# A change to a kernel

A Trainium2 kernel in Tile. Each change is traced through the code before it is run; then its result is given, and at the end why.

## The inputs

From the reference program:

~~~python
D_MODEL = 1024
BATCH = 1
SEQ = 512
DEPTH = 2
N_META = 16
CHUNK = 64
SUB = 16
RET_HEADS = 4
RET_DK = 128
RET_DV = 128
GLA_HEADS = 4
GLA_DK = 64
GLA_DV = 128
GLA_GATE_RANK = 16
GLA_TAU = 16.0
D_FF = 2816
CONV_W = 3
ROPE_BASE = 10000.0
EPS = 1e-6
RET_QK = RET_HEADS * RET_DK
RET_V = RET_HEADS * RET_DV
GLA_QK = GLA_HEADS * GLA_DK
GLA_V = GLA_HEADS * GLA_DV
D_MIX = RET_V + GLA_V
IN_SPLITS = (RET_QK, RET_QK, RET_V, RET_V, GLA_QK, GLA_QK, GLA_V, GLA_V, GLA_GATE_RANK)
IN_WIDTH = 2 * RET_QK + 2 * RET_V + 2 * GLA_QK + 2 * GLA_V + GLA_GATE_RANK
kernel_name = "hybrid_retention_gla_convffn"
_drawn_inputs = setup_inputs
def setup_inputs(seed: int = 0) -> dict:
    key = jax.random.key(seed)
    ks = jax.random.split(key, 18)
    nrm = lambda k, shape, s: jax.random.normal(k, shape, jnp.float32) * s
    gain = lambda k, shape: 1.0 + 0.02 * jax.random.normal(k, shape, jnp.float32)
    return {
        "x": nrm(ks[0], (BATCH, SEQ, D_MODEL), 1.0),
        "meta_tokens": nrm(ks[1], (N_META, D_MODEL), 1.0),
        "pre_mix_norm": gain(ks[2], (DEPTH, D_MODEL)),
        "w_in": nrm(ks[3], (DEPTH, D_MODEL, IN_WIDTH), D_MODEL ** -0.5),
        "gla_gate_w2": nrm(ks[4], (DEPTH, GLA_GATE_RANK, GLA_QK), GLA_GATE_RANK ** -0.5),
        "gla_gate_b": nrm(ks[5], (DEPTH, GLA_QK), 0.1),
        "ret_norm_w": gain(ks[6], (DEPTH, RET_V)),
        "gla_norm_w": gain(ks[7], (DEPTH, GLA_V)),
        "w_out": nrm(ks[8], (DEPTH, D_MIX, D_MODEL), D_MIX ** -0.5),
        "post_mix_norm": gain(ks[9], (DEPTH, D_MODEL)),
        "pre_ffn_norm": gain(ks[10], (DEPTH, D_MODEL)),
        "ffn_up": nrm(ks[11], (DEPTH, D_MODEL, 2 * D_FF), D_MODEL ** -0.5),
        "ffn_conv_w": nrm(ks[12], (DEPTH, CONV_W, 2 * D_FF), CONV_W ** -0.5),
        "ffn_conv_b": nrm(ks[13], (DEPTH, 2 * D_FF), 0.02),
        "ffn_down": nrm(ks[14], (DEPTH, D_FF, D_MODEL), D_FF ** -0.5),
        "post_ffn_norm": gain(ks[15], (DEPTH, D_MODEL)),
    }
def setup_inputs(seed=0):
    import zlib
    import numpy as np
    out = dict(_drawn_inputs(seed))
    spreads = {}
    factors = {'ret_norm_w': 2.885, 'gla_norm_w': 3.08, 'post_ffn_norm': 2.822}
    for name, (base, spread) in spreads.items():
        noise = np.random.default_rng([zlib.crc32(name.encode()), seed]).standard_normal(out[name].shape)
        drawn = base * np.exp(spread * noise) if base else spread * noise
        out[name] = __import__('jax').numpy.asarray(drawn.astype(out[name].dtype))
    for name, factor in factors.items():
        out[name] = (out[name] * factor).astype(out[name].dtype)
    return out
~~~

## The kernel

This version passes the check below. Parts that the changes do not touch are left out, as marked.

~~~python
import math
from contextlib import ExitStack
import concourse.bass as bass
import concourse.tile as tile
from concourse import mybir
from concourse._compat import with_exitstack
F16 = mybir.dt.float16
F32 = mybir.dt.float32
U8 = mybir.dt.uint8
AF = mybir.ActivationFunctionType
ALU = mybir.AluOpType
P = 128
NMETA = 16
SEQ = 512
L = NMETA + SEQ
D = 1024
KD = D // P
DEPTH = 2
INW = 3600
DFF = 2816
KF = DFF // P
NH = 4
EPS = 1e-6
TAU = 16.0
ROPE_BASE = 10000.0
CHUNKS = [(0, 128), (128, 128), (256, 128), (384, 128), (512, 16)]
SPLIT = 256
LEVELS = [1, 2, 4, 8, 16, 32, 64]
WX = [400, 272, 144, 16]
SX = 8.0
SW = 128.0
SA = 8.0
# ... lines 33 to 80 stand in the diff
        for _ in range(n):
            i = 0
            while i < len(self.bg):
                try:
                    if next(self.bg[i]) is None:
                        break
# ... lines 87 to 92 stand in the diff
    def g(self, shape, dt=F32, name="g"):
        return self.gen.tile(shape, dt, tag="g", name=name)
    def sm(self, shape, name, dt=F32, bufs=None):
        return self.small.tile(shape, dt, tag=name, name=name, **({"bufs": bufs} if bufs else {}))
    def mm(self, shape, name="mm"):
        return self.pmm.tile(shape, F32, tag="mm", name=name)
    def mx(self, shape, name="mx"):
        return self.pmx.tile(shape, F32, tag="mx", name=name)
# ... lines 101 to 131 stand in the diff
        self.sinT = c.tile([P, L], F32, name="sinT")
        self.dtab = c.tile([P, NH, L], F32, name="dtab")
        self.mask = c.tile([P, len(LEVELS), 64], U8, name="mask")
# ... lines 135 to 143 stand in the diff
        r = self.sm([P, 8], "rs_r")
        nc.vector.tensor_scalar(out=t[:w, :n], in0=ss, scalar1=scale, scalar2=eps, op0=ALU.mult, op1=ALU.add)
        nc.gpsimd.tensor_tensor(out=r[:w, :n], in0=t[:w, :n], in1=self.mhalf[:w, :n], op=ALU.pow)
        return r
# ... lines 148 to 154 stand in the diff
        w = n // nk
        st = self.mx([P, 8], "nst")
# ... lines 157 to 168 stand in the diff
            nc.scalar.activation(acc[:, :n], src, AF.Square)
        else:
            sq = self.sm([P, 272], "sq", bufs=3)
# ... lines 172 to 181 stand in the diff
            nc.vector.scalar_tensor_tensor(out=t[:, :n], in0=m[k][:, n0:n1], scalar=self.par[:, rpost + k : rpost + k + 1],
# ... lines 183 to 215 stand in the diff
                nc.sync.dma_start(xt[:NMETA, :], a["meta_tokens"])
# ... lines 217 to 241 stand in the diff
            for k in range(KD):
                if k % 4 == 0:
                    yield
                pt = self.mx([P, 272], "pth")
                for t in range(t0, t1):
                    c0, w = CHUNKS[t]
                    nc.tensor.transpose(pt[:, c0 - n0 : c0 - n0 + w], self.xs[t][:w, k * P : (k + 1) * P], self.ident[:w, :w])
                nc.scalar.activation(self.h[:, k, n0:n1], pt[:, : n1 - n0], AF.Copy)
    def plan(self):
        a = self.a
        self.blocks, self.key = [], {}
# ... lines 253 to 290 stand in the diff
        self.product(ps, [(u, k) for k in range(KD)], self.xh, n0, n1, m=m)
        evac(ps[:m, : n1 - n0], n0, n1)
    def vt_evac(self, vt):
        return lambda ps, n0, n1: self.nc.scalar.activation(vt[:, n0:n1], ps, AF.Copy, scale=IXW)
    def v_natural(self, vt):
        nc = self.nc
        vn = self.g([P, 4, P], F32, "vn")
        vnt = self.sm([16, P], "vnt", bufs=6)
        pt = self.mx([P, 4, P], "ptv")
        pt2 = self.mx([P, P], "ptv2")
        for j in range(4):
            nc.tensor.transpose(pt[:, j, :], vt[:, j * P : (j + 1) * P], self.ident)
        nc.tensor.transpose(pt2[:16, :], vt[:, 512:528], self.ident)
        nc.scalar.activation(vn, pt, AF.Copy)
        nc.scalar.activation(vnt, pt2[:16, :], AF.Copy)
        return lambda j: vn[:, j, :] if j < 4 else vnt
    def head_out(self, blocks, vn, wcol, gate, slot, ret):
        nc = self.nc
        o = self.mx([P, 4, P], "o")
        o2 = self.mx([P, P], "o2")
        for i in range(5):
            wi = CHUNKS[i][1]
            dst = o[:, i, :] if i < 4 else o2[:wi, :]
            for j in range(i + 1):
                wj = CHUNKS[j][1]
                nc.tensor.matmul(dst, blocks(j, i)[:wj], vn(j), start=j == 0, stop=j == i)
        yield
        mv = self.sm([P, 5, 2], "mv")
        nc.gpsimd.memset(mv[:, 4, :], 1.0)
        for i in range(5):
            wi = CHUNKS[i][1]
            src = o[:, i, :] if i < 4 else o2[:wi, :]
            st = self.sm([P, 6], "bst", bufs=8)
            nc.vector.bn_stats(out=st[:wi], in_=src)
            nc.vector.bn_aggr(out=mv[:wi, i, :], in_=st[:wi])
        if ret:
            r = self.rstd(mv[:, :, 1], 5, 1.0, EPS)
        else:
            q = self.sm([P, 5], "ms")
            nc.vector.tensor_tensor(out=q, in0=mv[:, :, 0], in1=mv[:, :, 0], op=ALU.mult)
            nc.vector.tensor_tensor(out=q, in0=q, in1=mv[:, :, 1], op=ALU.add)
            r = self.rstd(q, 5, 1.0, EPS * 64.0)
        yield
        on = self.g([P, 4, P], F32, "on")
        ont = self.sm([16, P], "ont", bufs=8)
        onv = lambda i: on[:, i, :] if i < 4 else ont
        for i in range(5):
            wi = CHUNKS[i][1]
            src = o[:, i, :] if i < 4 else o2[:wi, :]
            if ret:
                nc.vector.tensor_scalar(out=onv(i), in0=src, scalar1=mv[:wi, i, 0:1], scalar2=r[:wi, i : i + 1],
                                        op0=ALU.subtract, op1=ALU.mult)
            else:
                nc.vector.tensor_scalar(out=onv(i), in0=src, scalar1=r[:wi, i : i + 1], scalar2=None, op0=ALU.mult)
        while gate[0] is None:
            yield "waits"
        merged = self.merged[slot] = self.g([P, 2, L], F16, "merged")
        for t0, t1, n0, n1 in [(0, 2, 0, SPLIT), (2, 5, SPLIT, L)]:
            yield
            pt = self.mx([P, 272], "pto")
            for t in range(t0, t1):
                c0, w = CHUNKS[t]
                nc.tensor.transpose(pt[:, c0 - n0 : c0 - n0 + w], onv(t), self.ident[:w, :w])
            t = self.sm([P, 272], "tmp")
            n = n1 - n0
            nc.vector.scalar_tensor_tensor(out=t[:, :n], in0=pt[:, :n], scalar=self.par[:, wcol : wcol + 1], in1=gate[0][:, n0:n1],
                                           op0=ALU.mult, op1=ALU.mult)
            self.split(merged, t[:, :n], n0, n1)
    def rope(self, ps, dst, n0, n1):
        nc = self.nc
        n = n1 - n0
        b = self.sm([P, 272], "tmp")
        nc.vector.tensor_tensor(out=dst[:, n0:n1], in0=ps, in1=self.cosT[:, n0:n1], op=ALU.mult)
        nc.vector.tensor_tensor(out=b[0:64, :n], in0=ps[64:128], in1=self.sinT[64:128, n0:n1], op=ALU.mult)
        nc.vector.tensor_tensor(out=b[64:128, :n], in0=ps[0:64], in1=self.sinT[0:64, n0:n1], op=ALU.mult)
        nc.gpsimd.tensor_tensor(out=dst[:, n0:n1], in0=dst[:, n0:n1], in1=b[:, :n], op=ALU.add)
    def ret_scores(self, hd, kT, qT, res):
        nc = self.nc
        pa, pb, pc = self.g([P, L], F32, "pa"), self.g([P, 400], F32, "pb"), self.g([P, 432], F32, "pc")
        tiles = [pa, pb, pc[:, 0:272], pc[:, 272:416], pc[:, 416:432]]
        for j in range(5):
            c0, w = CHUNKS[j]
# ... lines 373 to 379 left out
    def gla_decay(self, l, gaT, pr, res):
        nc = self.nc
        col = R_GB + 2 * l + pr
# ... lines 383 to 385 left out
        for n0, n1 in ((0, SPLIT), (SPLIT, L)):
# ... lines 387 to 392 left out
        nc.scalar.activation(e, e, AF.Exp, scale=-1.0)
# ... lines 394 to 397 left out
        nc.scalar.activation(a, nb, AF.Exp, scale=0.25 / TAU)
# ... lines 399 to 401 left out
    def gla_scores(self, kq, a, res):
# ... lines 403 to 419 left out
        tot, toff = a, 0
        for li, lv in enumerate(LEVELS):
# ... lines 422 to 426 left out
            p0, b0, t0, l0 = [list(d) for d in k0.ap]
# ... lines 428 to 430 left out
            t2 = tot[:, : n // lv].rearrange("p (b two) -> p b two", two=2)
            nc.gpsimd.tensor_tensor(out=k0[:, :, 0, :], in0=k0[:, :, 0, :], in1=t2[:, :, 1:2].to_broadcast([P, nb, lv]), op=ALU.mult)
            q1 = v(qT[:, :n])[:, :, 1, :]
            nc.vector.tensor_tensor(out=q1, in0=q1, in1=t2[:, :, 0:1].to_broadcast([P, nb, lv]), op=ALU.mult)
            tn = tots[:, toff : toff + nb]
            toff += nb
            nc.vector.tensor_tensor(out=tn, in0=t2[:, :, 0], in1=t2[:, :, 1], op=ALU.mult)
            tot = tn
            for h in range(2):
                pb = self.mx([P, 512], "lps")
                ps, pst = pb[:, :256].rearrange("p (c t) -> p c t", c=4), pb[:16, 256:264]
                hs = slice(64 * h, 64 * h + 64)
                for c in range(5 if lv <= 8 else 4):
                    c0, w = CHUNKS[c]
                    keys = [x[hs, i, c0 : c0 + w] for i in range(2)]
                    qs = [v(x[hs, i, c0 : c0 + w])[:, :, 1, :] for i in range(2)]
# ... lines 447 to 452 left out
                else:
                    o4 = dg[h].rearrange("p c (b two l) -> p c b two l", two=2, l=lv)[:, :, :, 1, :]
                    m4 = self.mask[:, li, None, :].rearrange("p o (b l) -> p o b l", l=lv).to_broadcast([P, 4, 64 // lv, lv])
                    nc.vector.copy_predicated(o4, m4, ps.rearrange("p c (b l) -> p c b l", l=lv))
                if lv <= 8:
                    o4 = dt[:, h].rearrange("p (b two l) -> p b two l", two=2, l=lv)[:, :, 1, :]
                    m4 = self.mask[:16, li, :8].rearrange("p (b l) -> p b l", l=lv)
                    nc.vector.copy_predicated(o4, m4, pst.rearrange("p (b l) -> p b l", l=lv))
            yield
        kx = self.g([P, 2, 512], F16, "kx")
        self.split(kx, kT[:, :512], 0, 512)
        yield
# ... lines 465 to 469 left out
        for j in (2, 1, 0):
            nc.vector.tensor_scalar(out=qx[j][:, P:], in0=qx[j + 1], scalar1=tot[:, j + 1 : j + 2], scalar2=None, op0=ALU.mult)
        qha, qhb = self.g([P, 2, 400], F16, "qha"), self.g([P, 2, 432], F16, "qhb")
# ... lines 473 to 475 left out
        yield
        xs = []
        for h in range(2):
            hs = slice(64 * h, 64 * h + 64)
            row = []
            for j in range(4):
                ps = self.mx([P, 400], "xps")
# ... lines 483 to 487 left out
                nc.tensor.matmul(ps[:, :wj], k2[1], q2[0], start=False, stop=True)
                if j < 2:
                    xt = self.g([P, 400 if j == 0 else 432], F32, "xsc")
                t = xt[:, :wj] if j < 2 else xt[:, 272:416] if j == 2 else xt[:, 416:432]
                nc.scalar.activation(t, ps[:, :wj], AF.Copy)
                row.append(t)
            xs.append(row)
            yield
        def blocks(h):
            def f(j, i):
                if i == j:
                    return dg[h][:, j, :] if j < 4 else dt[:, h, :]
                b = P * (i - j - 1)
                return xs[h][j][:, b : b + CHUNKS[i][1]]
            return f
        res["sc"] = [blocks(0), blocks(1)]
    def mixer(self, l):
        nc = self.nc
        self.merged = [None] * KD
# ... lines 507 to 516 stand in the diff
                    out[nm, h] = self.g([16, L] if nm == "ga" else [P, L], F32, nm)
                t = out[nm, h]
                if nm in ("rk", "rq"):
                    self.rope(ps, t, n0, n1)
                else:
                    nc.scalar.activation(t[:, n0:n1], ps, AF.Silu if nm in gates_n else AF.Copy, scale=IXW)
            return f
        gates_n = ("gr", "rg")
        kq = [self.gen.tile([P, 2, L], F32, tag="kq", name="kq", bufs=2) for _ in range(2)]
        for pr in range(2):
            out["gk", pr], out["gq", pr] = kq[pr][:, 0, :], kq[pr][:, 1, :]
        def gla(pr):
            res = {}
            yield from self.gla_decay(l, out["ga", 0], pr, res)
            yield from self.gla_scores(kq[pr], res["a"], res)
            for h in range(2):
                hd = 2 * pr + h
                while ("gv", hd) not in vnat:
                    yield "waits"
                yield from self.head_out(res["sc"][h], vnat["gv", hd], R_GLA + 4 * l + hd, gates["gr", hd], 4 + hd, False)
        def ret(hd):
            res = {}
            yield from self.ret_scores(hd, out["rk", hd], out["rq", hd], res)
            while ("rv", hd) not in vnat:
                yield "waits"
            yield from self.head_out(res["sc"], vnat["rv", hd], R_RET + 4 * l + hd, gates["rg", hd], hd, True)
        def vtr(key):
            vnat[key] = self.v_natural(out[key])
            yield
        def done(nm, h):
            if (nm, h) == ("gq", 1):
                self.spawn(gla(0))
                self.spawn(gla(1))
            elif nm in ("gv", "rv"):
                self.bg.insert(0, vtr((nm, h)))
            elif nm == "rq":
# ... lines 553 to 566 stand in the diff
    def out_proj(self, l):
        nc = self.nc
# ... lines 569 to 585 stand in the diff
        lo = 0 if l < DEPTH - 1 else NMETA
        av = []
        us = {}
        def conv(u, c, col):
            ci = lambda i: 88 + (l * 3 + i) * 44 + col
            nc.vector.tensor_scalar(out=c[:, lo:L], in0=u[:, 2 + lo : 2 + L], scalar1=self.cvec[:, ci(2) : ci(2) + 1],
                                    scalar2=self.cvec[:, l * 44 + col : l * 44 + col + 1], op0=ALU.mult, op1=ALU.add)
# ... lines 593 to 634 stand in the diff
        m = [self.g([P, L], F32, "m") for _ in range(KD)]
# ... lines 636 to 656 stand in the diff
        for i in range(2):
# ... lines 658 to 691 stand in the diff
        final(1)
        part(1, (2,))
        final(2)
        part(1, (3,))
        final(3)
    def run(self):
# ... lines 698 to 713 stand in the diff
    Kern(ctx, tc, a).run()
_INS = ["x", "meta_tokens", "pre_mix_norm", "w_in", "gla_gate_w2", "gla_gate_b", "ret_norm_w", "gla_norm_w", "w_out",
        "post_mix_norm", "pre_ffn_norm", "ffn_up", "ffn_conv_w", "ffn_conv_b", "ffn_down", "post_ffn_norm"]
def _constants():
    import numpy as np
    c = {"c_ident": np.eye(P, dtype=np.float32)}
    half = 64
    inv = (ROPE_BASE ** (-(np.arange(half, dtype=np.float32) / np.float32(half)).astype(np.float64))).astype(np.float32)
    ang = (inv[:, None] * np.arange(L, dtype=np.float32)[None, :]).astype(np.float64)
    cos, sin = np.cos(ang) * IXW, np.sin(ang) * IXW
    c["c_cos"] = np.concatenate([cos, cos]).astype(np.float32)
    c["c_sin"] = np.concatenate([sin, -sin]).astype(np.float32)
    diff = np.arange(L)[None, :] - np.arange(P)[:, None]
    dec = np.zeros((P, NH, L))
    for h in range(NH):
        dec[:, h, :] = np.where(diff >= 0, np.exp(np.log(1.0 - 2.0 ** (-5.0 - h)) * np.maximum(diff, 0)), 0.0) * 128 ** -0.5
    c["c_decay"] = dec.reshape(P, NH * L).astype(np.float32)
    s = np.arange(P)[:, None]
    masks = []
    for lv in LEVELS:
        b = np.arange(64)[None, :] // lv
        masks.append((s // (2 * lv) == b) & (s % (2 * lv) < lv))
    c["c_mask"] = np.concatenate(masks, axis=1).astype(np.float32)
    return c
def kernel(**inputs):
    import numpy as np
    import concourse.bacc as bacc
    from concourse.bass_utils import run_bass_kernel_spmd
    nc = bacc.Bacc("TRN2", target_bir_lowering=False, num_devices=1)
    arrays, a = {}, {}
    src = {n: np.ascontiguousarray(inputs[n]) for n in _INS}
    src.update(_constants())
    for n, v in src.items():
        arrays[f"in_{n}"] = v
        a[n] = nc.dram_tensor(f"in_{n}", v.shape, mybir.dt.from_np(v.dtype), kind="ExternalInput").ap()
    a["out"] = nc.dram_tensor("out_0", (1, SEQ, D), F32, kind="ExternalOutput").ap()
# ... lines 750 to 753 left out
~~~

## The check

Each version is built for the chip and then run in the instruction-level simulator with its race detector on. The run must end, and the outputs must be finite and agree with the reference within bounds. A version can fail by a data race, a semaphore race, a deadlock, NaN or inf, wrong values, a read of memory that it has not written, or a refusal by the build. The simulator fills memory that was never written with NaN and refuses most reads of bytes that still belong to an earlier tile. Tile gives a tile its slot at its first write; tiles of one tag take their slots in the order in which the code first writes them, while other ready work may be reordered; a deadlock over slots is found when the kernel is built.

## Change 1, to the kernel above

~~~diff
--- before.py
+++ after.py
@@ -33,48 +33,47 @@
 IXW = 1.0 / (SX * SW)
 IW = 1.0 / SW
 TICK = 2
+STAGES = 5
+UNITS = 12
+SLOTS = 35
+AHEAD = 9
+LEAD = 8
+ULEAD = 4
 IAW = 1.0 / (SA * SW)
 C_RQ, C_RK, C_RV, C_RG, C_GQ, C_GK, C_GV, C_GR, C_GA = 0, 512, 1024, 1536, 2048, 2304, 2560, 3072, 3584
 R_PRE, R_POST, R_PREF, R_POSTF, R_RET, R_GLA, R_GB = 0, 16, 32, 48, 64, 72, 80
 NROW = 84
+TILES = [("ga", 0)] + [(nm, h) for nm, n in (("gk", 2), ("gq", 2), ("gv", 4)) for h in range(n)]
+TILES += [(nm, 2 * i + j) for i in range(2) for nm in ("rk", "rq", "rv") for j in range(2)]
+TILES += [(nm, h) for nm in ("gr", "rg") for h in range(4)]
+KPARTS = ((0, 8), (8, 8), (16, 6))
 class Block:
-    def __init__(self, kern, src, nk, cols, width, tag):
-        self.kern, self.src, self.nk, self.cols, self.width = kern, src, nk, cols, width
-        self.tag = tag
-        self.done = False
+    def __init__(self, kern, src, nk, c0, w):
+        self.kern, self.src, self.nk, self.c0, self.w = kern, src, nk, c0, w
+        self.unit = None
     def fetch(self):
-        if self.done:
+        if self.unit is not None:
             return
-        self.done = True
         nc = self.kern.nc
-        n = sum(w for _, w in self.cols)
-        st = self.kern.stage.tile([P, self.nk * n], F32, tag="stage", name="st")
-        stv = st.rearrange("p (k c) -> p k c", k=self.nk)
-        off = 0
-        for c0, w in self.cols:
-            nc.sync.dma_start(stv[:, :, off : off + w], self.src[:, c0 : c0 + w].rearrange("(k p) c -> p k c", p=P))
-            off += w
-        self.units = []
-        for o in range(0, n, self.width):
-            w = min(self.width, n - o)
-            u = self.kern.wpool.tile([P, 2, self.nk, w], F16, tag="unit", name="unit")
-            s = stv[:, :, o : o + w]
-            nc.scalar.activation(u[:, 0], s, AF.Copy, scale=SW)
-            nc.vector.scalar_tensor_tensor(out=u[:, 1], in0=s, scalar=SW, in1=u[:, 0], op0=ALU.mult, op1=ALU.subtract)
-            self.units.append(u)
+        st = self.kern.stage.tile([P, self.nk, self.w], F32, tag="stage", name="st")
+        nc.sync.dma_start(st, self.src[:, self.c0 : self.c0 + self.w].rearrange("(k p) c -> p k c", p=P))
+        u = self.unit = self.kern.wpool.tile([P, 2, self.nk, self.w], F16, tag="unit", name="unit")
+        nc.scalar.activation(u[:, 0], st, AF.Copy, scale=SW)
+        nc.vector.scalar_tensor_tensor(out=u[:, 1], in0=st, scalar=SW, in1=u[:, 0], op0=ALU.mult, op1=ALU.subtract)
 class Kern:
     def __init__(self, ctx, tc, a):
         self.tc, self.nc, self.a = tc, tc.nc, a
         nc = self.nc
         pool = lambda name, bufs, **kw: ctx.enter_context(tc.tile_pool(name=name, bufs=bufs, **kw))
         self.const = pool("const", 1)
-        self.stage = pool("stage", 2)
-        self.wpool = pool("wpool", 12)
-        self.gen = pool("gen", 36)
+        self.stage = pool("stage", STAGES)
+        self.wpool = pool("wpool", UNITS)
+        self.gen = pool("gen", SLOTS)
         self.small = pool("small", 4)
         self.pmm = pool("pmm", 3, space=bass.MemoryType.PSUM)
         self.pmx = pool("pmx", 5, space=bass.MemoryType.PSUM)
         self.bg = []
+        self.rate = 1
     def spawn(self, gen):
         self.bg.append(gen)
     def tick(self, n=1):
@@ -87,6 +86,11 @@
                     i += 1
                 except StopIteration:
                     self.bg.pop(i)
+    def finish(self, gen):
+        if gen in self.bg:
+            self.bg.remove(gen)
+        for _ in gen:
+            pass
     def drain(self):
         while self.bg:
             self.tick(TICK)
@@ -101,31 +105,43 @@
     def constants(self):
         nc, a, c = self.nc, self.a, self.const
         self.ident = c.tile([P, P], F32, name="ident")
+        self.ones = c.tile([P, P], F32, name="ones")
+        self.mhalf = c.tile([P, 8], F32, name="mhalf")
+        self.par = c.tile([P, NROW], F32, name="par")
+        self.pars = c.tile([P, 48], F32, name="pars")
+        self.cvec = c.tile([P, 4 * 88], F32, name="cvec")
+        nc.gpsimd.memset(self.mhalf, -0.5)
+        nc.gpsimd.memset(self.ones, 1.0)
         nc.sync.dma_start(self.ident, a["c_ident"])
+    def first_gains(self):
+        nc, a = self.nc, self.a
+        r0 = self.g([P, P], F32, "rows")
+        nc.sync.dma_start(r0[:16, :], a["pre_mix_norm"].rearrange("l (t p) -> (l t) p", p=P))
+        pt = self.mx([P, 16], "ptc")
+        nc.tensor.transpose(pt, r0[:16, :], self.ident[:16, :16])
+        nc.vector.tensor_copy(self.par[:, 0:16], pt)
+        nc.vector.tensor_scalar(out=self.pars[:, 0:16], in0=pt, scalar1=SX, scalar2=None, op0=ALU.mult)
+    def gains(self):
+        nc, a = self.nc, self.a
         rows = [self.g([P, P], F32, "rows") for i in range(5)]
-        r0 = rows[0]
-        for nm, off in (("pre_mix_norm", R_PRE), ("post_mix_norm", R_POST), ("pre_ffn_norm", R_PREF), ("post_ffn_norm", R_POSTF),
+        for nm, off in (("post_mix_norm", R_POST), ("pre_ffn_norm", R_PREF), ("post_ffn_norm", R_POSTF),
                         ("ret_norm_w", R_RET), ("gla_norm_w", R_GLA), ("gla_gate_b", R_GB)):
             n = 2 * a[nm].shape[1] // P
-            nc.scalar.dma_start(r0[off : off + n, :], a[nm].rearrange("l (t p) -> (l t) p", p=P))
-        nc.scalar.dma_start(rows[1][:88, :], a["ffn_conv_b"].rearrange("l (t p) -> (l t) p", p=P))
+            nc.sync.dma_start(rows[0][off - 16 : off - 16 + n, :], a[nm].rearrange("l (t p) -> (l t) p", p=P))
+        nc.sync.dma_start(rows[1][:88, :], a["ffn_conv_b"].rearrange("l (t p) -> (l t) p", p=P))
         cw = a["ffn_conv_w"].rearrange("l i (t p) -> (l i t) p", p=P)
         for i in range(3):
-            nc.scalar.dma_start(rows[2 + i][:88, :], cw[88 * i : 88 * (i + 1), :])
+            nc.sync.dma_start(rows[2 + i][:88, :], cw[88 * i : 88 * (i + 1), :])
+        yield
         pt = self.mx([P, 512], "ptc")
-        nc.tensor.transpose(pt[:, :NROW], r0[:NROW, :], self.ident[:NROW, :NROW])
+        n = NROW - 16
+        nc.tensor.transpose(pt[:, :n], rows[0][:n, :], self.ident[:n, :n])
         for i in range(4):
             nc.tensor.transpose(pt[:, 96 + 88 * i : 96 + 88 * (i + 1)], rows[1 + i][:88, :], self.ident[:88, :88])
-        self.par = c.tile([P, NROW], F32, name="par")
-        nc.vector.tensor_copy(self.par, pt[:, :NROW])
-        self.cvec = c.tile([P, 4 * 88], F32, name="cvec")
+        nc.vector.tensor_copy(self.par[:, 16:], pt[:, :n])
+        nc.vector.tensor_scalar(out=self.pars[:, 16:], in0=pt[:, :32], scalar1=SX, scalar2=None, op0=ALU.mult)
         nc.vector.tensor_copy(self.cvec, pt[:, 96 : 96 + 352])
-        self.pars = c.tile([P, 48], F32, name="pars")
-        nc.vector.tensor_scalar(out=self.pars, in0=self.par[:, 0:48], scalar1=SX, scalar2=None, op0=ALU.mult)
-        self.ones = c.tile([P, P], F32, name="ones")
-        nc.gpsimd.memset(self.ones, 1.0)
-        self.mhalf = c.tile([P, 8], F32, name="mhalf")
-        nc.gpsimd.memset(self.mhalf, -0.5)
+        yield
     def mixer_constants(self):
         nc, a, c = self.nc, self.a, self.const
         self.cosT = c.tile([P, L], F32, name="cosT")
@@ -135,9 +151,12 @@
         mf = self.g([P, len(LEVELS), 64], F32, "maskf")
         nc.sync.dma_start(mf, a["c_mask"].rearrange("p (l c) -> p l c", l=len(LEVELS)))
         nc.gpsimd.tensor_copy(out=self.mask, in_=mf)
+        yield
         nc.sync.dma_start(self.cosT, a["c_cos"])
         nc.sync.dma_start(self.sinT, a["c_sin"])
+        yield
         nc.sync.dma_start(self.dtab, a["c_decay"].rearrange("p (h t) -> p h t", h=NH))
+        yield
     def rstd(self, ss, n, scale, eps, w=P):
         nc = self.nc
         t = self.sm([P, 8], "rs_t")
@@ -148,7 +167,7 @@
     def split(self, dst, src, n0, n1):
         self.nc.scalar.activation(dst[:, 0, n0:n1], src, AF.Copy)
         self.nc.vector.tensor_tensor(out=dst[:, 1, n0:n1], in0=src, in1=dst[:, 0, n0:n1], op=ALU.subtract)
-    def token_rstd(self, acc, n0, n1):
+    def token_rstd(self, acc, n0, n1, out):
         nc = self.nc
         n = n1 - n0
         nk = next(i for i in range(1, 9) if n % i == 0 and n // i <= P)
@@ -157,12 +176,13 @@
         for i in range(nk):
             nc.tensor.matmul(st[:w, i : i + 1], acc[:, i * w : (i + 1) * w], self.ones[:, :1], start=True, stop=True)
         r = self.rstd(st[:w, :nk], nk, 1.0 / D, EPS, w)
+        yield
         bc = self.mx([P, 272], "nbc")
         for i in range(nk):
             dg = self.sm([P, P], "ndg")
             nc.vector.tensor_scalar(out=dg[:w, :w], in0=self.ident[:w, :w], scalar1=r[:w, i : i + 1], scalar2=None, op0=ALU.mult)
             nc.tensor.matmul(bc[:, i * w : (i + 1) * w], self.ones[:w, :], dg[:w, :w], start=True, stop=True)
-        return bc
+        out.append(bc)
     def sumsq(self, acc, k, src, n, last):
         nc = self.nc
         if k == 0:
@@ -172,10 +192,13 @@
             nc.scalar.activation(sq[:, :n], src, AF.Square)
             eng = nc.vector if last else nc.gpsimd
             eng.tensor_tensor(out=acc[:, :n], in0=acc[:, :n], in1=sq[:, :n], op=ALU.add)
-    def post_norm(self, m, acc, n0, n1, rpost):
+    def norms(self, m, acc, xh, n0, n1, rpost, rpre):
         nc = self.nc
         n = n1 - n0
-        bc = self.token_rstd(acc, n0, n1)
+        yield
+        out = []
+        yield from self.token_rstd(acc, n0, n1, out)
+        bc = out[0]
         acc2 = self.sm([P, 272], "acc", bufs=4)
         for k in range(KD):
             t = self.sm([P, 272], "tmp")
@@ -183,33 +206,33 @@
                                            in1=bc[:, :n], op0=ALU.mult, op1=ALU.mult)
             nc.gpsimd.tensor_tensor(out=self.h[:, k, n0:n1], in0=self.h[:, k, n0:n1], in1=t[:, :n], op=ALU.add)
             self.sumsq(acc2, k, self.h[:, k, n0:n1], n, True)
-        return acc2
-    def pre_norm(self, acc2, xh, n0, n1, rpre):
-        nc = self.nc
-        n = n1 - n0
-        bc = self.token_rstd(acc2, n0, n1)
+            if k in (3, 6):
+                yield
+        yield
+        yield from self.token_rstd(acc2, n0, n1, out)
+        bc = out[1]
         for k in range(KD):
             t = self.sm([P, 272], "tmp")
             nc.vector.scalar_tensor_tensor(out=t[:, :n], in0=self.h[:, k, n0:n1], scalar=self.pars[:, rpre + k : rpre + k + 1],
                                            in1=bc[:, :n], op0=ALU.mult, op1=ALU.mult)
             self.split(xh[k], t[:, :n], n0, n1)
-    def product(self, ps, units, rhs, n0, n1, m=P, first=True, last=True):
+    def product(self, ps, units, rhs, n0, n1, m=P):
         nc = self.nc
         n = n1 - n0
         tot = len(units)
-        for i, (u, k, x) in enumerate(zip(units, range(tot), rhs)):
-            w, kk = u
-            st, sp = first and i == 0, last and i == tot - 1
-            nc.tensor.matmul(ps[:m, :n], w[:, 0, kk, :m], x[:, 0, n0:n1], start=st, stop=False)
+        for i, ((w, kk), x) in enumerate(zip(units, rhs)):
+            nc.tensor.matmul(ps[:m, :n], w[:, 0, kk, :m], x[:, 0, n0:n1], start=i == 0, stop=False)
             nc.tensor.matmul(ps[:m, :n], w[:, 0, kk, :m], x[:, 1, n0:n1], start=False, stop=False)
-            nc.tensor.matmul(ps[:m, :n], w[:, 1, kk, :m], x[:, 0, n0:n1], start=False, stop=sp)
+            nc.tensor.matmul(ps[:m, :n], w[:, 1, kk, :m], x[:, 0, n0:n1], start=False, stop=i == tot - 1)
+            if i % 8 == 7 and i + 1 < tot:
+                self.tick(self.rate)
     def load_x(self):
         nc, a = self.nc, self.a
         self.xh = [self.g([P, 2, L], F16, "xh") for _ in range(KD)]
         self.h = self.const.tile([P, KD, L], F32, name="h")
-        ss = self.const.tile([P, 8], F32, name="ss")
-        nc.vector.memset(ss, 1.0)
-        xs, ys = [], []
+        self.ss = self.const.tile([P, 8], F32, name="ss")
+        nc.vector.memset(self.ss, 1.0)
+        self.xs = []
         for t, (c0, w) in enumerate(CHUNKS):
             xt = self.wpool.tile([P, D], F32, tag="unit", name="xt")
             if t == 0:
@@ -217,25 +240,31 @@
                 nc.sync.dma_start(xt[NMETA:, :], a["x"][0, : P - NMETA, :])
             else:
                 nc.sync.dma_start(xt[:w, :], a["x"][0, c0 - NMETA : c0 - NMETA + w, :])
-            xs.append(xt)
-        for t, (c0, w) in enumerate(CHUNKS):
-            y = self.wpool.tile([P, D], F32, tag="unit", name="yt")
-            nc.scalar.activation(y[:w], xs[t][:w], AF.Square, accum_out=ss[:w, t : t + 1])
-            r = self.rstd(ss[:, t : t + 1], 1, 1.0 / D, EPS)
-            nc.vector.tensor_scalar(out=y[:w], in0=xs[t][:w], scalar1=r[:w, 0:1], scalar2=None, op0=ALU.mult)
-            ys.append(y)
-        groups = [(0, 2, 0, 256), (2, 5, 256, 528)]
-        for t0, t1, n0, n1 in groups:
-            for k in range(KD):
-                pt = self.mx([P, 272], "ptx")
-                for t in range(t0, t1):
-                    c0, w = CHUNKS[t]
-                    nc.tensor.transpose(pt[:, c0 - n0 : c0 - n0 + w], ys[t][:w, k * P : (k + 1) * P], self.ident[:w, :w])
-                n = n1 - n0
-                nc.scalar.activation(self.xh[k][:, 0, n0:n1], pt[:, :n], AF.Copy, scale=self.pars[:, R_PRE + k : R_PRE + k + 1])
-                nc.vector.scalar_tensor_tensor(out=self.xh[k][:, 1, n0:n1], in0=pt[:, :n], scalar=self.pars[:, R_PRE + k : R_PRE + k + 1],
-                                               in1=self.xh[k][:, 0, n0:n1], op0=ALU.mult, op1=ALU.subtract)
-        self.xs = xs
+            self.xs.append(xt)
+            if t == 1:
+                self.first_gains()
+    def first_xh(self, t0, t1, n0, n1):
+        nc = self.nc
+        n = n1 - n0
+        ys = {}
+        for t in range(t0, t1):
+            w = CHUNKS[t][1]
+            y = ys[t] = self.wpool.tile([P, D], F32, tag="unit", name="yt")
+            nc.scalar.activation(y[:w], self.xs[t][:w], AF.Square, accum_out=self.ss[:w, t : t + 1])
+            r = self.rstd(self.ss[:, t : t + 1], 1, 1.0 / D, EPS)
+            nc.vector.tensor_scalar(out=y[:w], in0=self.xs[t][:w], scalar1=r[:w, 0:1], scalar2=None, op0=ALU.mult)
+            yield
+        for k in range(KD):
+            pt = self.mx([P, 272], "ptx")
+            for t in range(t0, t1):
+                c0, w = CHUNKS[t]
+                nc.tensor.transpose(pt[:, c0 - n0 : c0 - n0 + w], ys[t][:w, k * P : (k + 1) * P], self.ident[:w, :w])
+            gain = self.pars[:, R_PRE + k : R_PRE + k + 1]
+            nc.scalar.activation(self.xh[k][:, 0, n0:n1], pt[:, :n], AF.Copy, scale=gain)
+            nc.vector.scalar_tensor_tensor(out=self.xh[k][:, 1, n0:n1], in0=pt[:, :n], scalar=gain,
+                                           in1=self.xh[k][:, 0, n0:n1], op0=ALU.mult, op1=ALU.subtract)
+            if k % 2:
+                yield
     def raw_h(self):
         nc = self.nc
         for t0, t1, n0, n1 in [(0, 2, 0, 256), (2, 5, 256, 528)]:
@@ -253,38 +282,28 @@
         def add(key, *args):
             self.key[key] = len(self.blocks)
             self.blocks.append(Block(self, *args))
+        cols = {"rk": C_RK, "rq": C_RQ, "rv": C_RV, "rg": C_RG, "gk": C_GK, "gq": C_GQ, "gv": C_GV, "gr": C_GR}
         for l in range(DEPTH):
-            w = a["w_in"][l]
-            add((l, "ga"), w, KD, [(C_GA, 16)], 128, "u")
-            for nm, c0, n in (("gk", C_GK, 1), ("gq", C_GQ, 1), ("gv", C_GV, 2)):
-                for i in range(n):
-                    add((l, nm, i), w, KD, [(c0 + 256 * i, 256)], 128, "u")
-            two = lambda nm, c0, i: add((l, nm, i), w, KD, [(c0 + 256 * i, 256)], 128, "u")
-            for i in range(2):
-                for nm, c0 in (("rk", C_RK), ("rq", C_RQ), ("rv", C_RV)):
-                    two(nm, c0, i)
-            for nm, c0 in (("gr", C_GR), ("rg", C_RG)):
-                two(nm, c0, 0)
-                two(nm, c0, 1)
-            for i in range(4):
-                add((l, "out", i), a["w_out"][l], KD, [(256 * i, 256)], 128, "u")
-            for i in range(KF // 2):
-                add((l, "upa", i), a["ffn_up"][l], KD, [(256 * i, 256)], 128, "u")
-                add((l, "upg", i), a["ffn_up"][l], KD, [(DFF + 256 * i, 256)], 128, "u")
+            for nm, h in TILES:
+                add((l, nm, h), a["w_in"][l], KD, *((C_GA, 16) if nm == "ga" else (cols[nm] + P * h, P)))
+            for i in range(KD):
+                add((l, "out", i), a["w_out"][l], KD, P * i, P)
+            for i in range(KF):
+                add((l, "upa", i), a["ffn_up"][l], KD, P * i, P)
+                add((l, "upg", i), a["ffn_up"][l], KD, DFF + P * i, P)
             if l < DEPTH - 1:
-                for i in range(4):
-                    for kk, nk in ((0, 8), (8, 8), (16, 6)):
-                        add((l, "dn", i, kk), a["ffn_down"][l][kk * P : (kk + nk) * P], nk, [(256 * i, 256)], 128, "u")
+                for i in range(KD):
+                    for kk, nk in KPARTS:
+                        add((l, "dn", i, kk), a["ffn_down"][l][kk * P : (kk + nk) * P], nk, P * i, P)
             else:
                 for i in range(2):
                     for kk in range(0, KF, 2):
-                        add((l, "dn", i, kk), a["ffn_down"][l][kk * P : (kk + 2) * P], 2, [(512 * i, 512)], 512, "u")
-        self.ahead = 4
-    def block(self, *key):
+                        add((l, "dn", i, kk), a["ffn_down"][l][kk * P : (kk + 2) * P], 2, 512 * i, 512)
+    def block(self, *key, ahead=AHEAD):
         i = self.key[key]
-        for j in range(i, min(len(self.blocks), i + self.ahead)):
+        for j in range(i, min(len(self.blocks), i + ahead)):
             self.blocks[j].fetch()
-        return self.blocks[i].units
+        return self.blocks[i].unit
     def project(self, u, evac, half, m=P):
         n0, n1 = ((0, SPLIT), (SPLIT, L))[half]
         ps = self.mm([P, 272], "pj")
@@ -507,10 +526,6 @@
         self.w2 = self.g([16, 256], F32, "w2")
         nc.sync.dma_start(self.w2, self.a["gla_gate_w2"][l])
         out, vnat, gates = {}, {}, {("gr", h): [None] for h in range(4)} | {("rg", h): [None] for h in range(4)}
-        tiles = [("ga", 0)]
-        tiles += [(nm, h) for nm, n in (("gk", 2), ("gq", 2), ("gv", 4)) for h in range(n)]
-        tiles += [(nm, 2 * i + j) for i in range(2) for nm in ("rk", "rq", "rv") for j in range(2)]
-        tiles += [(nm, h) for nm in ("gr", "rg") for h in range(4)]
         def evac(nm, h):
             def f(ps, n0, n1):
                 if (nm, h) not in out:
@@ -553,14 +568,16 @@
                 self.spawn(ret(h))
             elif nm in gates_n:
                 gates[nm, h][0] = out[nm, h]
-        lead = 6
-        seq = [(t, 0) for t in tiles[:lead]] + [(t, 1) for t in tiles[:lead]] + [(t, hf) for t in tiles[lead:] for hf in range(2)]
-        for (nm, h), half in seq:
-            u = self.block(l, *((nm,) if nm == "ga" else (nm, h // 2)))[h % 2 if nm != "ga" else 0]
-            self.project(u, evac(nm, h), half, m=16 if nm == "ga" else P)
+        self.rate = TICK
+        seq = [(t, 0) for t in TILES[:LEAD]] + [(t, 1) for t in TILES[:LEAD]] + [(t, hf) for t in TILES[LEAD:] for hf in range(2)]
+        for i, ((nm, h), half) in enumerate(seq):
+            if i == LEAD:
+                self.finish(self.later)
+            self.project(self.block(l, nm, h), evac(nm, h), half, m=16 if nm == "ga" else P)
             if half:
                 done(nm, h)
             self.tick(TICK)
+        self.rate = 1
         self.drain()
     def halves(self, l):
         return ((0 if l < DEPTH - 1 else 14, SPLIT), (SPLIT, L))
@@ -569,17 +586,20 @@
         m = [self.g([P, L], F32, "m") for _ in range(KD)]
         xh = [self.g([P, 2, L], F16, "xh") for _ in range(KD)]
         order = [4, 5, 6, 7, 0, 1, 2, 3]
+        gens = []
         for n0, n1 in self.halves(l):
             acc = self.sm([P, 272], "acc", bufs=4)
             for ct in range(KD):
-                u = self.block(l, "out", ct // 2)[ct % 2]
+                u = self.block(l, "out", ct)
                 ps = self.mm([P, 272], "po")
                 self.product(ps, [(u, k) for k in order], [self.merged[k] for k in order], n0, n1)
                 nc.scalar.activation(m[ct][:, n0:n1], ps[:, : n1 - n0], AF.Copy, scale=IW)
                 self.sumsq(acc, ct, m[ct][:, n0:n1], n1 - n0, ct == KD - 1)
-            acc2 = self.post_norm(m, acc, n0, n1, R_POST + 8 * l)
-            self.pre_norm(acc2, xh, n0, n1, R_PREF + 8 * l)
-        self.xh = xh
+                self.tick()
+            gens.append(self.norms(m, acc, xh, n0, n1, R_POST + 8 * l, R_PREF + 8 * l))
+            self.spawn(gens[-1])
+        self.finish(gens[0])
+        self.xh, self.later = xh, gens[1]
     def ffn_up(self, l):
         nc = self.nc
         base = 0 if l < DEPTH - 1 else 14
@@ -593,42 +613,42 @@
             for i in (1, 0):
                 nc.vector.scalar_tensor_tensor(out=c[:, lo:L], in0=u[:, i + lo : i + L], scalar=self.cvec[:, ci(i) : ci(i) + 1],
                                                in1=c[:, lo:L], op0=ALU.mult, op1=ALU.add)
-        def one(key, i, s, half):
+        def one(key, i, half):
             n0, n1 = self.halves(l)[half]
-            unit = self.block(l, key, i)[s]
+            unit = self.block(l, key, i)
             if half == 0:
                 u = self.g([P, 2 + L], F32, "u")
                 if l < DEPTH - 1:
                     nc.gpsimd.memset(u[:, 0:2], 0.0)
-                us[(key, i, s)] = u
-            u = us[(key, i, s)]
+                us[key, i] = u
+            u = us[key, i]
             ps = self.mm([P, 272], "pu")
             self.product(ps, [(unit, k) for k in range(KD)], self.xh, n0, n1)
             nc.scalar.activation(u[:, 2 + n0 : 2 + n1], ps[:, : n1 - n0], AF.Copy, scale=IXW)
-        def finish(i, s):
-            col = 2 * i + s
+            self.tick()
+        def finish(col):
             ca = self.g([P, L], F32, "ca")
             cg = self.g([P, L], F32, "cg")
-            conv(us.pop(("upa", i, s)), ca, col)
-            conv(us.pop(("upg", i, s)), cg, KF + col)
+            conv(us.pop(("upa", col)), ca, col)
+            conv(us.pop(("upg", col)), cg, KF + col)
             nc.scalar.activation(ca[:, lo:], ca[:, lo:], AF.Gelu_apprx_tanh)
             nc.vector.scalar_tensor_tensor(out=cg[:, lo:], in0=ca[:, lo:], scalar=SA, in1=cg[:, lo:], op0=ALU.mult, op1=ALU.mult)
             t = self.g([P, 2, L], F16, "ffa")
             self.split(t, cg[:, lo:], lo, L)
             av.append(t)
-        lead = 3
-        pairs = [(i, x) for i in range(KF // 2) for x in range(2)]
         for half in range(2):
-            for i, x in pairs[:lead]:
-                one("upa", i, x, half)
-                one("upg", i, x, half)
-        for i, x in pairs[:lead]:
-            finish(i, x)
-        for i, x in pairs[lead:]:
+            for i in range(ULEAD):
+                one("upa", i, half)
+                one("upg", i, half)
+            if half == 0:
+                self.finish(self.later)
+        for i in range(ULEAD):
+            finish(i)
+        for i in range(ULEAD, KF):
             for half in range(2):
-                one("upa", i, x, half)
-                one("upg", i, x, half)
-            finish(i, x)
+                one("upa", i, half)
+                one("upg", i, half)
+            finish(i)
         return av
     def ffn_down(self, l, av):
         nc = self.nc
@@ -636,21 +656,24 @@
         xh = [self.g([P, 2, L], F16, "xh") for _ in range(KD)]
         accs = [self.sm([P, 272], "acc", bufs=4) for _ in range(2)]
         hv = ((0, SPLIT), (SPLIT, L))
+        gens = []
         for g in range(2):
             for half, (n0, n1) in enumerate(hv):
                 for ct in range(4 * g, 4 * g + 4):
                     ps = self.mm([P, 272], "pd")
                     units = []
-                    for kk, nk in ((0, 8), (8, 8), (16, 6)):
-                        u = self.block(l, "dn", ct // 2, kk)[ct % 2]
+                    for kk, nk in KPARTS:
+                        u = self.block(l, "dn", ct, kk, ahead=12 if half == 0 else AHEAD)
                         units += [(u, k) for k in range(nk)]
                     self.product(ps, units, av, n0, n1)
                     nc.scalar.activation(m[ct][:, n0:n1], ps[:, : n1 - n0], AF.Copy, scale=IAW)
                     self.sumsq(accs[half], ct, m[ct][:, n0:n1], n1 - n0, ct == KD - 1)
+                    self.tick()
                 if g == 1:
-                    acc2 = self.post_norm(m, accs[half], n0, n1, R_POSTF + 8 * l)
-                    self.pre_norm(acc2, xh, n0, n1, R_PRE + 8 * (l + 1))
-        self.xh = xh
+                    gens.append(self.norms(m, accs[half], xh, n0, n1, R_POSTF + 8 * l, R_PRE + 8 * (l + 1)))
+                    self.spawn(gens[-1])
+        self.finish(gens[0])
+        self.xh, self.later = xh, gens[1]
     def last_down(self, l, av):
         nc = self.nc
         gbc = [self.g([P, 512], F32, "gbc") for _ in range(2)]
@@ -658,34 +681,52 @@
             nc.gpsimd.dma_start(gbc[i], self.a["post_ffn_norm"][l : l + 1, 512 * i : 512 * (i + 1)].to_broadcast([P, 512]))
         ys = [[self.g([P, 512], F32, "yo") for _ in range(2)] for _ in range(4)]
         ss = self.sm([P, 8], "sso", bufs=1)
+        keep = {}
         def part(i, toks):
-            pss = [self.mm([P, 512], "pl") for _ in toks]
+            pss = [self.mm([P, 512], "pl") if i or j < 3 else self.mx([P, 512], "pl") for j, _ in enumerate(toks)]
             for k in range(KF):
-                u = self.block(l, "dn", i, k // 2 * 2)[0]
+                u = self.block(l, "dn", i, k // 2 * 2)
                 for ps, t in zip(pss, toks):
                     c0 = NMETA + P * t
                     xa, xb = av[k][:, 0, c0 : c0 + P], av[k][:, 1, c0 : c0 + P]
                     nc.tensor.matmul(ps, xa, u[:, 0, k % 2, :], start=k == 0, stop=False)
                     nc.tensor.matmul(ps, xa, u[:, 1, k % 2, :], start=False, stop=False)
                     nc.tensor.matmul(ps, xb, u[:, 0, k % 2, :], start=False, stop=k == KF - 1)
+                if k % 4 == 3:
+                    self.tick()
             for ps, t in zip(pss, toks):
-                nc.vector.tensor_scalar(out=ys[t][i], in0=ps, scalar1=IAW, scalar2=None, op0=ALU.mult)
+                if i == 0:
+                    nc.vector.tensor_scalar(out=ys[t][0], in0=ps, scalar1=IAW, scalar2=None, op0=ALU.mult)
+                else:
+                    keep[t] = ps
                 sq = self.g([P, 512], F32, "sqo")
-                nc.scalar.activation(sq, ys[t][i], AF.Square, accum_out=ss[:, 2 * t + i : 2 * t + i + 1])
+                nc.scalar.activation(sq, ps, AF.Square, scale=IAW, accum_out=ss[:, 2 * t + i : 2 * t + i + 1])
         def final(t):
             c0 = NMETA + P * t
             s = self.sm([P, 1], "sst")
             nc.vector.tensor_tensor(out=s, in0=ss[:, 2 * t : 2 * t + 1], in1=ss[:, 2 * t + 1 : 2 * t + 2], op=ALU.add)
             r = self.rstd(s, 1, 1.0 / D, EPS)
+            rw = self.sm([P, 1], "rw")
+            nc.vector.tensor_scalar(out=rw, in0=r[:, 0:1], scalar1=IAW, scalar2=None, op0=ALU.mult)
+            for i in (1, 0):
+                sl = slice(512 * i, 512 * (i + 1))
+                y = ys[t][i]
+                nc.vector.scalar_tensor_tensor(out=y, in0=keep[t] if i else y, scalar=rw[:, 0:1] if i else r[:, 0:1], in1=gbc[i],
+                                               op0=ALU.mult, op1=ALU.mult)
+                nc.vector.tensor_tensor(out=y, in0=y, in1=hps[t][i], op=ALU.add)
+                nc.sync.dma_start(self.a["out"][0, P * t : P * (t + 1), sl], y)
+        hps = {}
+        def residual(t):
+            c0 = NMETA + P * t
+            hps[t] = [self.g([P, 512], F32, "hp") for _ in range(2)]
             for i in range(2):
-                sl = slice(512 * i, 512 * (i + 1))
                 hp = self.mx([P, 4, P], "hp")
                 for k in range(4):
                     nc.tensor.transpose(hp[:, k, :], self.h[:, 4 * i + k, c0 : c0 + P], self.ident)
-                y = ys[t][i]
-                nc.vector.scalar_tensor_tensor(out=y, in0=y, scalar=r[:, 0:1], in1=gbc[i], op0=ALU.mult, op1=ALU.mult)
-                nc.vector.tensor_tensor(out=y, in0=y, in1=hp.rearrange("p a b -> p (a b)"), op=ALU.add)
-                nc.sync.dma_start(self.a["out"][0, P * t : P * (t + 1), sl], y)
+                nc.scalar.activation(hps[t][i], hp.rearrange("p a b -> p (a b)"), AF.Copy)
+                yield
+        for t in range(4):
+            self.spawn(residual(t))
         part(0, (0, 1, 2, 3))
         part(1, (0, 1))
         final(0)
@@ -698,16 +739,19 @@
         self.plan()
         self.constants()
         self.load_x()
-        self.mixer_constants()
+        self.finish(self.first_xh(0, 2, 0, SPLIT))
+        self.block(0, "ga", 0, ahead=3)
+        self.later = self.first_xh(2, 5, SPLIT, L)
+        for gen in (self.later, self.gains(), self.mixer_constants(), self.raw_h()):
+            self.spawn(gen)
         for l in range(DEPTH):
-            if l == 0:
-                self.spawn(self.raw_h())
             self.mixer(l)
             self.out_proj(l)
             av = self.ffn_up(l)
             if l < DEPTH - 1:
                 self.ffn_down(l, av)
             else:
+                self.finish(self.later)
                 self.last_down(l, av)
 @with_exitstack
 def hybrid_trunk(ctx: ExitStack, tc: tile.TileContext, a):
~~~

### Trace

1. The diff in order.
- Constants: `STAGES = 5` (was 2), `UNITS = 12` (unchanged), `SLOTS = 35` (was 36), `AHEAD = 9`, `LEAD = 8`, `ULEAD = 4`.
- `Block`: one unit per block, staged as `[P, self.nk, self.w]` F32, for most blocks `[P, 8, 128]`.
- `finish`: removes a generator from `bg` and runs it to its end.
- `constants`, `first_gains`, `gains`: the columns of `par`/`pars` are written in two parts.
- `mixer_constants`, `token_rstd`, `norms`, `first_xh`: become generators.
- `product`: ticks every eighth unit.
- `load_x`: keeps five `xt` tiles in tag `unit`; `yt` moves to `first_xh`.
- `plan`, `block`: finer blocks, with `ahead` as a parameter.
- `mixer`, `out_proj`, `ffn_up`, `ffn_down`: deferred second halves in `self.later`.
- `last_down`: `keep` in PSUM, `rw`, and eight `hp` tiles in tag `g`.
- `run`: new start order.

2. Space. A stage slot goes from 8×256×4 = 8192 to 4096 bytes, so the stage pool goes from 16384 to 20480. A unit slot stays 2×8×128×2 = 4096. The `g` slot holds at most `[P, 2 + L]` F32 = 2120 bytes, padded to 2144, and one slot goes. `rw` adds about 128. Net growth is 4096 − 2144 + 128 = 2080 bytes. The total includes small tags on left-out lines and cannot be formed; nothing printed shows an overflow.

3. `par` and `cosT` under deferred writers. Does a reader come before the write? `bg` starts as later, gains, mixer_constants, raw_h, and `tick` breaks at the first `None`, so the front generator finishes first. Yields are 3+4 = 7 for later, 2, 3, and 4 for raw_h: 16 in all. `rope` first runs at seq entry 18 (16 lead entries, then `gv` 3 twice), after 36 single ticks. `gla` is spawned behind `gains`. The writers are issued first, and `pars[:, 0:16]` is written in `load_x`. This closes.

4. `xh` second half. The seq runs eight half-0 entries, then `if i == LEAD: self.finish(self.later)` before any half 1. `ffn_up` does the same after its half-0 group. This closes on those lines.

5. New operands. In `final`, `in0=keep[t]` is PSUM while `gbc` is SBUF, so there is one PSUM tensor input, which the Trainium skill's PSUM page allows for VectorE. `nc.scalar.activation(hps[t][i], hp...)` reads PSUM and writes SBUF, both allowed to ScalarE. `rw` carries IAW for the unscaled PSUM half, and the Square uses `scale=IAW`, so the values agree.

6. Tag `unit` at the start: do 12 slots carry it? `load_x` writes five `xt`. `first_xh(0, 2, ...)` writes two `yt`, which are released after the first-half transposes. `self.block(0, "ga", 0, ahead=3)` writes units 0 to 2. Then the first seq entry calls `self.block(l, nm, h)` with `ahead` 9: the loop fetches j = 0..8, so units 3 to 8 are written before the first tick. Five `xt` plus nine units is 14, against 12 slots.

7. Can two slots come free before units 7 and 8? Units 0 to 6 are `ga`, `gk` 0–1, `gq` 0–1, `gv` 0–1. Each is read again in its half-1 entry, which needs `xh[k][:, :, 256:528]` from `first_xh(2, 5)`. That generator first writes three `yt` in the same tag, behind unit 8 in code order. So no unit is released first.

8. Could an `xt` be released instead? `xs[0]` and `xs[1]` are last read by the transposes of `raw_h` into `pth`, tag `mx`. The `ptx` tiles of `first_xh(2, 5)` come earlier in that tag, and they read `yt`, which sits behind unit 8. With first writes of a tag in code order, `pth` cannot pass `ptx`. `xs[2..4]` are also read by `raw_h`. The circle is: unit 7 needs a slot from an `xt` or an earlier unit; both need `yt`; `yt` comes after unit 7. It does not open.

9. Tag `g` in `last_down`, checked separately. `av` holds 22 tiles, all read through `part(1, (3,))`. `gbc` holds 2 until `final(3)`. Each `part` ticks at k = 3, 7, 11, 15, 19, five times. The four `residual` generators yield eight times: in `part(0, ...)` they write `hps[0]`, `hps[1]` and `hps[2][0]`; in `part(1, (0, 1))` its first three ticks write `hps[2][1]`, `hps[3][0]`, `hps[3][1]`. The four `ys[t][0]` are written between these, at the end of `part(0)`.

10. Count at `hps[3][1]`: 22 + 2 + 4 + 7 = 35 live, and this tile is the 36th of 35. The first release among them would be in `final(0)`, which needs the `ss` columns from the part-1 `sqo` and writes `ys[0][1]`; both are `g` tiles later in code order. The `av` tiles need `part(1, (3,))`, whose `pl` is a fourth `mm` tile while `keep[0..2]` hold all three `pmm` slots until `final(0)`. This circle is closed as well.

11. Remaining places. In `ffn_down`, `ahead=12` puts up to 12 units against 12 slots with no other unit live past its last read except those just used, so the oldest frees first in order. The 4th `pl` in `part(0)` takes an `mx` slot beside `hp`, leaving four of five. Neither adds a fault.

12. Weighing. Two slot circles stand: the one in tag `unit` at the first mixer entry (step 8) is met first, and the one in tag `g` in `last_down` (step 10) is independent of it. Both follow from counts and code order, on every schedule. The forecast is a deadlock over slots, found when the kernel is built.

Verdict before the run: it deadlocks (chance of passing: 5 in 100).

### Result

The version deadlocked.

~~~text
DeadlockException: Deadlock detected!
Tile mv_2894 (needed by I-2895, InstMemset from kernel.py::338) is waiting for a slot of tag 'mv' (without tag= or offset=, a tile's tag is its name) of pool 'small' (bufs=4); all of that tag's slots are held by mv_1505, mv_2225, mv_2429, mv_2596.
Tile unit_208 (needed by I-209, InstActivation from kernel.py::61) is waiting for a slot of tag 'unit' (without tag= or offset=, a tile's tag is its name) of pool 'wpool' (bufs=12); all of that tag's slots are held by unit_169, unit_174, unit_179, unit_188, unit_193, unit_198, unit_203, xt_107, xt_109, xt_111, xt_96, xt_99.
Tile st_420 (needed by I-421, InstDMACopy from kernel.py::59) is waiting for a slot of tag 'stage' of pool 'stage' (bufs=5); all of that tag's slots are held by st_206, st_211, st_257, st_307, st_362.
If the tiles on a line above must be live at the same time, raise bufs= for their tag or give some of them another tag.
  line 794, in kernel: with tile.TileContext(nc) as tc:
~~~

## Trying a fix

Steps 6 to 8 found it: unit_208 is the eighth unit, behind seven units and five xt, and AHEAD = 9 fetched it before the three yt. The st_420 and mv_2894 lines likely follow. Step 10's circle in tag g, from spawning four residuals, needs its own cure.

~~~diff
--- before.py
+++ after.py
@@ -574,5 +574,6 @@
             if i == LEAD:
                 self.finish(self.later)
-            self.project(self.block(l, nm, h), evac(nm, h), half, m=16 if nm == "ga" else P)
+            u = self.block(l, nm, h, ahead=3 if l == 0 and i < LEAD else AHEAD)
+            self.project(u, evac(nm, h), half, m=16 if nm == "ga" else P)
             if half:
                 done(nm, h)
@@ -726,9 +727,10 @@
                 nc.scalar.activation(hps[t][i], hp.rearrange("p a b -> p (a b)"), AF.Copy)
                 yield
-        for t in range(4):
+        for t in range(3):
             self.spawn(residual(t))
         part(0, (0, 1, 2, 3))
         part(1, (0, 1))
         final(0)
+        self.spawn(residual(3))
         final(1)
         part(1, (2,))
~~~

Only four units now precede the third yt: 5 + 4 + 3 = 12. The eighth unit waits for raw_h, which needs no unit. In last_down, 22 av, 2 gbc, 4 ys and 6 hp leave one of 35 slots for sqo, then ys[0][1]; residual(3) follows final(0). Pool sizes stay as changed. The risk is a hidden fault: 35 slots of g in the mixer, whose lines are partly left out, or the SBUF total. Chance of passing: 66 in 100.

The patched version passed the check.

The pass confirms that both circles are gone with `STAGES`, `UNITS`, `SLOTS` and `AHEAD` as changed, so the patch cures the fault; it was not run on a chip. It gives up deeper prefetch in the first eight entries of layer 0, and the fourth `residual` starts only after `final(0)`. No run tested the `last_down` lines alone, so their need rests on the count.

## Why change 1 failed

First writes of a tag follow code order, as the check states, so a prefetch that finds no free slot must not stand before tiles of its own tag that have to be written before a slot can be freed. Before the change, `load_x` wrote and consumed all `yt` before any weight block was fetched, so only `xt` stayed beside units. In `last_down`, `hp` stayed in PSUM and took no slot of tag `g`; copied there, it must not fill the slots that `sqo` and `ys[t][1]` need before `final` releases any.

On a chip. The build stops while the instructions are being ordered, so no program exists and nothing reaches a chip.

The trace in hindsight. Steps 6 to 8 decided the circle in tag `unit`.

Step 3 holds: the generators yield 7, 2, 3 and 4 times, 16 in all, and the eight entries before `LEAD` tick 16 times, so `finish` there finds `later` already run to its end. In the patched version `raw_h` therefore follows closely, and the eighth unit can wait for it.

Step 11 undercounts at "up to 12 units": the first half's later calls fetch past the group's twelve units, which the second half still reads. The extra units wait, the second half needs none of them, and the conclusion stands.

The second circle, steps 9 and 10, is not named in the message and was not run alone. The patched version lacks it by count, since only three residuals take `g` slots before `final(0)`. The trace did not foresee the `stage` and `mv` lines.

To carry over. When a prefetch is made deeper, or the work that frees slots is deferred, in a tag that also holds long-lived input tiles, count both against the slots, and check whether the work that frees them first writes a tile of the same tag later in the code.
